# A change to a kernel

A Trainium2 kernel in raw Bass. Each change is traced through the code before it is run; then its result is given, and at the end why.

## The inputs

From the reference program:

~~~python
D_MODEL = 1024
BATCH = 1
SEQ = 512
DEPTH = 2
GRID_W = 64
CTX_LEN = 256
EPS = 1e-6
N_BRANCH = 4
BR_W = 512
CONV_K = 31
RET_HEADS = 4
RET_DIM = BR_W // RET_HEADS
MLSTM_HEADS = 4
MLSTM_DIM = BR_W // MLSTM_HEADS
MLSTM_CONV_K = 3
MLSTM_GATES = 4 * MLSTM_HEADS
ATTN_HEADS = 8
ATTN_KV_HEADS = 2
ATTN_DIM = BR_W // ATTN_HEADS
WINDOW = 128
BLOCK = 128
CHUNK = 128
ROPE_BASE = 10000.0
NEG_INIT = -1e30
PEER_HEADS = 8
PEER_KEYS = 128
PEER_EXPERTS = PEER_KEYS * PEER_KEYS
PEER_QDIM = 256
PEER_TOPK = 16
PEER_TOKENS = 128
CONV_IN = 2 * BR_W
RET_IN = 4 * BR_W
MLSTM_IN = 4 * BR_W + MLSTM_GATES
ATTN_IN = ATTN_HEADS * ATTN_DIM + 2 * ATTN_KV_HEADS * ATTN_DIM
GATE_IN = N_BRANCH * D_MODEL
IN_SPLITS = (CONV_IN, RET_IN, MLSTM_IN, ATTN_IN, GATE_IN)
P_IN = CONV_IN + RET_IN + MLSTM_IN + ATTN_IN + GATE_IN
kernel_name = "hybrid_gated_dit_peer_block"
~~~

The reference program's inputs, by name, type and shape:

~~~text
x: float32 [1, 512, 1024]
c: float32 [1, 1024]
ctx: float32 [1, 256, 1024]
c_ctx: float32 [1024]
mod_w: float32 [2, 1024, 6144]
mod_b: float32 [2, 6144]
norm1_g: float32 [2, 1024]
norm2_g: float32 [2, 1024]
w_in: float32 [2, 1024, 10000]
conv_w: float32 [2, 31, 512]
conv_b: float32 [2, 512]
conv_ln_g: float32 [2, 512]
conv_ln_b: float32 [2, 512]
ret_decay: float32 [2, 2, 4]
mlstm_conv_w: float32 [2, 3, 1024]
mlstm_conv_b: float32 [2, 1024]
mlstm_gate_b: float32 [2, 4, 4]
attn_sink: float32 [2, 8]
w_branch: float32 [2, 4, 512, 1024]
w_out: float32 [2, 1024, 1024]
peer_wq: float32 [2, 1024, 2048]
peer_keys: float32 [2, 2, 128, 128]
peer_u: float32 [2, 16384, 1024]
peer_v: float32 [2, 16384, 1024]
final_g: float32 [1024]
~~~

## The kernel

This version passes the check below. Parts that the changes do not touch are left out, as marked.

~~~python
from contextlib import ExitStack
from typing import NamedTuple
import numpy as np
import concourse.bass as bass
from concourse import mybir
P = 128
D = 1024
KD = D // P
CTX, LAT = 256, 512
TOK = CTX + LAT
NB = TOK // P
CB = CTX // P
DEPTH = 2
GRID_W = 64
BR = 512
BB = BR // P
NH = 4
TAPS = 31
AH, AD, AKV = 8, 64, 2
EPS = 1e-6
NEG = -1e30
HEADS, TOPK, KEYS = 8, 16, 128
# ... lines 23 to 32 left out
W = 256
# ... lines 34 to 36 left out
RING = 4
COLS = 4
MOD_RING = 4
MOD_K = KD // 2
MOD_GROUPS = 6 * D // W // COLS
MOD_NOW = [(0, 0), (0, 1)]
MOD_LATER = [(l, g) for l in range(2) for g in range(MOD_GROUPS) if (l, g) not in MOD_NOW]
LATER_RING = 3
# ... lines 45 to 59 left out
C0, L0 = Pass("c0", 0, 0, CTX, True), Pass("l0", 0, CTX, LAT, True)
C1, L1 = Pass("c1", 1, 0, CTX, False), Pass("l1", 1, CTX, LAT, True)
PASSES = (C0, L0, C1, L1)
def blocks_of(p):
    return list(range(p.t0 // P, (p.t0 + p.n) // P))
# ... lines 65 to 88 left out
    buffer, before = {}, {}
    for call in (PC0, PL0, PL1):
        last, reader = call.first + len(call.blocks) - 1, {}
        for it in range(call.first, last + 2):
# ... lines 93 to 112 left out
    parts, at = [], 0
# ... lines 114 to 149 left out
NCONST = sum(n for _, n in CONST.values())
# ... lines 151 to 155 left out
NPAR = _at
# ... lines 157 to 174 left out
        self.nc, self.ctx, self.known = nc, ctx, known
# ... lines 176 to 181 left out
    def done(self, ins, sem, step=None, by=1):
# ... lines 183 to 187 left out
    def at(self, *step):
        sem, value = self.known[step] if self.known else ("first_building", 1)
        return self.sem(sem), value
    def mark(self, step, sem):
        self.sem(sem)
        self.marks[step] = (sem, self.count[sem])
# ... lines 194 to 216 left out
    for _ in range(n):
# ... lines 218 to 240 left out
    for _ in range(5):
# ... lines 242 to 256 left out
def build(nc, ins, out, known):
    ctx = ExitStack()
    with ctx:
        fl = Flow(nc, ctx, known)
        at = fl.at
        SIZE = 53100
# ... lines 263 to 269 left out
        banks = [ctx.enter_context(nc.psum_tensor(f"bank{i}", [P, 512], F32)) for i in range(8)]
        CT, PR, SM = take(NCONST), take(NPAR), take(640)
        WR = take(RING * KD * W)
        HT = take(KD * LAT)
# ... lines 274 to 279 left out
        GR = take(8 * D)
        low0, low1 = top[0] - (SLOTS * 32 + NSCORE + W + 2 * D + 3336 + 10 * D), top[0]
        MA = take(SIZE - top[0])
        MAN = MA.shape[1]
        WRr = WR.rearrange("p (r n) -> p r n", r=RING)
        def const(name):
            at, n = CONST[name]
            return CT[:, at:at + n]
        def par(name):
            at, n = PAR[name]
            return PR[:, at:at + n]
# ... lines 291 to 296 left out
        SIL = small(KD * 2)
        SC1, SH1 = small(2 * KD), small(2 * KD)
        LG, KDEC, CDEC, QDEC = small(8), small(8), small(8), small(8)
        SINK = small(AH)
        GB = small(2)
        SSQ, RSQ, RSB = small(NB), small(NB), small(NB)
        T8 = [small(8) for _ in range(3)]
        AW = [small(4) for _ in range(4)]
        KEYT = small(2 * KEYS)
# ... lines 306 to 311 left out
        ident = const("ident")
# ... lines 313 to 333 left out
        def HTk(p):
            return HT[:, 0:KD * p.n].rearrange("p (k t) -> p k t", k=KD)
        def YS(p, i):
            return MA[:, i * BB * LAT:i * BB * LAT + BB * p.n].rearrange("p (b t) -> p b t", b=BB)
        def norm_rows(p, x):
            return norm_work()[0][:, x % 2, :]
        def norm_work():
            x, xn, sq = lay(0, 2 * D, 2 * D, D)
            return rows4(x, 2), rows4(xn, 2), sq
        def conv_work(p):
# ... lines 344 to 346 left out
            if p.t0:
                cp, sg = lay(5 * D, BB * (p.n + TAPS - 1), 2 * p.n)
                sq, rs = lay(5 * D + BB * (p.n + TAPS - 1) + 2 * p.n, BB * p.n, p.n)
                return rows4(cp, BB), rows4(sg, 2), rows4(sq, BB), rs
            cp, sg, sq, rs = lay(MAN - (BB * (p.n + TAPS - 1) + 7 * p.n), BB * (p.n + TAPS - 1), 2 * p.n, BB * p.n, p.n)
# ... lines 352 to 381 left out
        def mls_work(p, h=0):
            nb = p.n // P
            base = 3 * BB * LAT if p.out else 0
            if woven(p):
                early = 2 * p.n, 2 * p.n, nb * 2 * E1, nb * 2 * E1, nb * 2 * P, p.n, p.n, p.n, p.n, p.n, KD * P
                pads = 2 * (p.n + 2), 2 * (p.n + 2)
                if p is C0:
                    k0, k1, v0, v1, cols, m, ra, rf, rb, rw, gw, p0, p1 = lay(4 * BB * LAT, *early, *pads)
                    c_, yc = GR_TOP[:, 0:8 * E1], GR_TOP[:, 8 * E1:12 * E1]
                    (y, es), (kw,) = lay_odd(1, nb * W, 2 * W), lay_odd(2, 2 * W)
                else:
                    k0, k1, v0, v1, cols, m, ra, rf, rb, rw, gw = lay_low(RET_LOW, *early)
                    c_, y, es, kw, yc, p0, p1 = lay(4 * BB * LAT, 2 * 2 * 2 * E1, nb * W, 2 * W, 2 * W, 2 * 2 * E1, *pads)
# ... lines 395 to 463 left out
        PLAN = []
# ... lines 465 to 481 left out
        def whole(src, k=KD):
# ... lines 483 to 488 left out
        MODS = len(PLAN)
        LATER_PLAN = [("mod", l, g, half) for l, g in MOD_LATER for half in range(KD // MOD_K)]
        def later_slot(name):
            x, size = LATER_PLAN.index(name) % LATER_RING, MOD_K * COLS * W
            return LATER[:, x * size:(x + 1) * size].rearrange("p (k n) -> p k n", k=MOD_K)
        for p in PASSES:
# ... lines 495 to 525 left out
            for f in range(len(halves_of(p))):
# ... lines 527 to 537 left out
                        plan_gate(l, pn, f, j, i)
                        plan_branch(l, pn, f, j, i)
                for j in range(D // WIDE):
                    plan_wide(("out", pn, f, j), ins["w_out"][l], j * WIDE)
                for g in range(HEADS // 2):
# ... lines 543 to 552 stand in the diff
        MR, MB = GR[:, 0:MODW], GR[:, MODW:2 * MODW]
        class Thread:
            def __init__(self, eng, name):
                self.eng, self.name, self.sem, self.stg = eng, name, None, None
            def part(self, part):
                self.sem = f"{part}_{self.name}"
                fl.sem(self.sem)
            def finish(self):
                if self.stg is not None:
# ... lines 562 to 570 left out
            def step(self, *step):
                fl.count[self.sem] += 1
                if step:
                    fl.marks[step] = (self.sem, fl.count[self.sem])
                return fl.sem(self.sem), 1
            def latest(self, but=0):
                return fl.sem(self.sem), fl.count[self.sem] - but
# ... lines 578 to 592 left out
        def bank_of(name):
            return banks[banks_of[name]]
        @block.tensor
        def _(eng):
            mn, pr = Thread(eng, "tensor"), Thread(eng, "tensor")
            md = Thread(eng, "tensor")
            mm = nc.tensor.matmul
            def turn(dst, src, eye):
                return nc.tensor.transpose(dst, src, eye)
            def bank(name, ring=None):
                if ring is None:
                    x = taken["next"] % taken["banks"]
                    taken["next"] = x + 1
                else:
                    x = BESIDE[ring][taken[ring] % len(BESIDE[ring])]
                    taken[ring] += 1
                banks_of[name] = x
                if x in last_in:
                    eng.wait_ge(*at("read", last_in[x]))
                last_in[x] = name
                return banks[x]
            def share_banks(n):
                taken["banks"] = n
            def weight(name, k=KD):
                n = SLOT[name]
                eng.wait_ge(*at("loaded", name))
                return WRr[:, n % RING, 0:k * W].rearrange("p (k n) -> p k n", k=k)
            def weight_wide(name):
                n = SLOT[name]
                eng.wait_ge(*at("loaded", name))
                return WRr[:, n % RING, :].rearrange("p (k n) -> p k n", k=QK)
            def used(name):
                fl.mark(("used", name), mn.sem)
# ... lines 626 to 636 left out
            def tokens(tag, p, h, t, c0, n):
# ... lines 638 to 642 left out
                if t == p.n // P - 1:
                    used((tag, p.name, h))
                return n / 256 * 3.5
            def rotate(tag, p, m, perm, src):
                b = bank((tag + "_rot", p.name, m))
                eng.wait_ge(*at(tag + "_raw", p.name, m))
                mm(b[:, 0:p.n], const(perm), src, start=True, stop=True).then_inc(*mn.step("full", (tag + "_rot", p.name, m)))
                return 0.9
            def mod():
# ... lines 652 to 659 stand in the diff
                    name = ("mod", l, g, half)
                    eng.wait_ge(*at("loaded", name))
                    w = mod_slot(SLOT[name]) if (l, g) in MOD_NOW else later_slot(name)
                    for k in range(half * MOD_K, (half + 1) * MOD_K):
                        for j in range(COLS):
                            i = mm(b[32 * j:32 * j + 2, 0:W], SIL[:, 2 * k:2 * k + 2], w[:, k % MOD_K, j * W:(j + 1) * W],
                                   start=(k == 0), stop=(k == KD - 1), tile_position=(0, 32 * j))
                    i.then_inc(*th.step())
                    fl.mark(("used", name), th.sem)
                fl.mark(("full", ("mod", l, g)), th.sem)
            def mod_later():
                for l, g in MOD_LATER:
                    mod_group(md, l, g)
# ... lines 673 to 678 stand in the diff
                for x in range(x0, x1):
                    t = blocks_of(p)[x]
                    for half in range(2):
                        b = bank(("xT", p.name, t, half))
                        eng.wait_ge(*at("xn", p.name, t))
                        for k in range(4):
                            kk = half * 4 + k
                            i = turn(b[:, k * P:(k + 1) * P], xn[:, x % 2, kk * P:(kk + 1) * P], ident)
                        i.then_inc(*mn.step("full", ("xT", p.name, t, half)))
                    yield 2.2
                yield 0.1
# ... lines 690 to 710 left out
            def rest(p):
                eng.wait_ge(*at("end", "vector", "peer1"))
                yield from norm_blocks(p, p.n // P - 1, p.n // P)
                for half in range(2):
                    eng.wait_ge(*at("read", ("xT", p.name, blocks_of(p)[-1], half)))
# ... lines 716 to 732 left out
            def conv_end(p):
                _, _, sq, _ = conv_work(p)
# ... lines 735 to 741 left out
            def ret(p, h):
                if h == 0 or not woven(p):
                    mn.stage((f"ret{h}", p.name))
                R = ret_work(p, h)
# ... lines 746 to 961 left out
                    fl.mark(("full", ("as", pn, t, f, 0)), mn.sem)
# ... lines 963 to 1047 left out
            def outp(p, f):
                mn.stage((f"out{f}", p.name))
                pn = p.name
                def transposed(x, t):
                    for half in range(2):
                        b = bank(("hT", pn, t, half))
                        eng.wait_ge(*at("h2", pn, t))
                        for k in range(4):
                            kk = half * 4 + k
# ... lines 1057 to 1114 left out
            def turned(th, name, src, ready, at_col):
# ... lines 1116 to 1119 left out
                nc.tensor.transpose(banks[5][:, at_col:at_col + P], src, ident).then_inc(*th.step("full", name))
# ... lines 1121 to 1177 left out
                yield from weave(mls_scan(p, 1), attn_in(p), u["attn_in"] / u["scan"])
                yield from weave(attn_mix(p), merge_part(p, 0, merge_parts(p, 0)[0]), u["merge"] / u["attn_mix"])
                yield from tail(p, 0)
            def tail(p, f):
# ... lines 1182 to 1189 stand in the diff
            fl.marks[("cost", "c0")] = costs
            pr.part("peer0")
            share_banks(BANKS)
            side, costs = peer(PC0), []
            side_by_side("l0", mixer(L0), side, ROUTE + 3 * SLOTS, 1.0, costs)
            fl.marks[("cost", "l0")] = costs
            for _ in side:
                pass
# ... lines 1198 to 1224 left out
        def _(eng):
# ... lines 1226 to 1228 left out
            def rope(tag, p, m, cos, sin, raw, dst):
                eng.wait_ge(*at("full", (tag + "_rot", p.name, m)))
                b = bank_of((tag + "_rot", p.name, m))
                v.tensor_tensor(dst, raw, const(cos), ALU.mult).then_inc(*mn.step())
                eng.wait_ge(*mn.latest())
                v.tensor_tensor(raw, b[:, 0:p.n], const(sin), ALU.mult).then_inc(*mn.step("read", (tag + "_rot", p.name, m)))
                eng.wait_ge(*mn.latest())
# ... lines 1236 to 1246 stand in the diff
                for j in range(COLS):
                    v.tensor_tensor(mod_rows(MR, j, l)[:, g, :], b[32 * j:32 * j + 2, 0:W], mod_rows(MB, j, l)[:, g, :],
                                    ALU.add).then_inc(*th.step("read", ("mod", l, g)))
            def mod_later():
                for l, g in MOD_LATER:
                    mod_group(md, l, g)
                    if g == MOD_GROUPS - 1:
                        fl.mark(("mod_rows", l, 1), md.sem)
                    yield 0
# ... lines 1256 to 1295 stand in the diff
                v.memset(conv_work(p)[0], 0.0).then_inc(*mn.step())
                eng.wait_ge(*mn.latest())
                yield from conv_part(p, 0)
            def opening(p):
                yield from norm(p)
                yield from conv(p)
            def rest(p):
                yield from norm_blocks(p, p.n // P - 1, p.n // P)
# ... lines 1304 to 1349 left out
            def conv_taps(p, h, part, size=8):
                cp, cw, cb, y = conv_work(p)[0], par("conv_w"), par("conv_b"), YS(p, 0)
                eng.wait_ge(*at("conv_glu", p.name, h, len(token_parts(p)) - 1))
                for j in range(size * part, min(size * part + size, TAPS)):
                    for m in (2 * h, 2 * h + 1):
# ... lines 1355 to 1358 left out
                        else:
                            eng.wait_ge(*mn.latest(1 if j % size else 0))
# ... lines 1361 to 1371 left out
            def conv_end(p):
                pn = p.name
                rs, y = conv_work(p)[3], YS(p, 0)
# ... lines 1375 to 1377 left out
                    v.tensor_tensor(y[:, m, :], y[:, m, :], b[:, 0:p.n], ALU.subtract).then_inc(*mn.step("read", ("conv", "mean", pn)))
# ... lines 1379 to 1386 left out
            def ret(p, h):
# ... lines 1388 to 1390 left out
                for tag in ("rk", "rv", "rq"):
# ... lines 1392 to 1394 left out
                    elif tag == "rk" or p.out:
# ... lines 1396 to 1398 left out
                        if p.t0:
                            for m in range(2):
                                dst = R["K"][:, m, :] if tag == "rk" else YS(p, 1)[:, 2 * h + m, :]
# ... lines 1402 to 1419 left out
            def ret_scan(p, h):
# ... lines 1421 to 1423 left out
                for u in range(nb + 1):
# ... lines 1425 to 1442 left out
                    if u == nb:
# ... lines 1444 to 1447 left out
                        for n in range(nb):
                            for d in range(2):
# ... lines 1450 to 1455 left out
                                for x in range(2):
                                    v.scalar_tensor_tensor(new[:, x * P:(x + 1) * P], old[:, x * P:(x + 1) * P],
                                                           CDEC[:, 4 * d + 2 * h + x:4 * d + 2 * h + x + 1],
                                                           new[:, x * P:(x + 1) * P], ALU.mult, ALU.add).then_inc(*mn.step())
# ... lines 1460 to 1489 left out
                        fl.mark(("read", ("rB", pn, h, c)), mn.sem)
# ... lines 1491 to 1500 left out
            def rows(p):
# ... lines 1502 to 1506 left out
                eng.wait_ge(*mn.latest())
                eng.wait_ge(*at("loaded", ("mgate", pn, 0)))
                src = WRr[:, SLOT[("mgate", pn, 0)] % RING, 0:KD * 16].rearrange("p (k n) -> p k n", k=KD)
                for qd, kind in enumerate((0, 2, 1, 3)):
# ... lines 1511 to 1517 stand in the diff
                v.tensor_scalar(A_[0:64, :], b[0:64, 0:p.n], GB[0:64, 0:1], None, ALU.add).then_inc(*mn.step())
                v.tensor_scalar(F_[0:64, :], b[64:128, 0:p.n], GB[64:128, 1:2], None, ALU.add).then_inc(*mn.step("read", ("mgate", pn)))
                eng.wait_ge(*mn.latest())
                v.scalar_tensor_tensor(B[0:64, :], F_[0:64, :], -1.0, F_[0:64, :], ALU.mult, ALU.max).then_inc(*mn.step("mabs", pn))
# ... lines 1522 to 1524 left out
                v.tensor_tensor(F_[0:64, :], F_[0:64, :], B[0:64, :], ALU.subtract).then_inc(*mn.step())
# ... lines 1526 to 1539 left out
                v.tensor_tensor(A_[0:64, :], A_[0:64, :], B[0:64, :], ALU.subtract).then_inc(*mn.step())
# ... lines 1541 to 1544 left out
                for n in range(nb):
# ... lines 1546 to 1555 left out
                    for d in range(2):
# ... lines 1557 to 1560 left out
                        v.tensor_tensor(M0[q, n + 1:n + 2], MM[q, e:e + 1], B[q, e:e + 1], ALU.add).then_inc(*mn.step())
                        v.tensor_scalar(WP[q, s], MM[q, s], M0[q, n:n + 1], -1.0, ALU.subtract, ALU.mult).then_inc(*mn.step())
                        v.tensor_scalar(F_[q, s], A_[q, s], MM[q, e:e + 1], None, ALU.subtract).then_inc(*mn.step())
                    eng.wait_ge(*mn.latest())
                v.tensor_tensor(B[0:64, :], B[0:64, :], MM[0:64, :], ALU.add).then_inc(*mn.step("mrowlogs", pn))
# ... lines 1566 to 1577 left out
            def mls(p, h):
# ... lines 1579 to 1586 left out
                def taps(tag, m):
                    ch = 2 * h + m + (BB if tag == "mk" else 0)
                    dst = M["K"][:, m, :] if tag == "mk" else YS(p, 2)[:, 2 * h + m, :]
# ... lines 1590 to 1614 left out
            def mls_scan(p, h):
# ... lines 1616 to 1622 left out
                for u in range(len(steps) + 4):
# ... lines 1624 to 1647 left out
                    if 1 <= u <= len(steps):
# ... lines 1649 to 1667 left out
                            fl.mark(("read", ("mAB", pn, h, d, c, x)), mn.sem)
                        if p.out:
# ... lines 1670 to 1678 left out
                            for x in range(2):
                                dst = M["y"][:, c, x * P:(x + 1) * P]
# ... lines 1681 to 1789 left out
                            v.scalar_tensor_tensor(acc, g, 1.0, b[:, :], ALU.add, ALU.mult).then_inc(*mn.step("read", ("branch", pn, f, j, i_, q)))
                        else:
                            v.scalar_tensor_tensor(g, g, 1.0, b[:, :], ALU.add, ALU.mult).then_inc(*mn.step("read", ("branch", pn, f, j, i_, q)))
# ... lines 1793 to 1910 left out
                fl.mark(("read", ("idxT", it)), r.sem)
# ... lines 1912 to 2094 left out
            for x in range(4):
# ... lines 2096 to 2100 left out
                v.tensor_scalar(RSQ[:, t:t + 1], SSQ[:, t:t + 1], 1.0 / D, EPS, ALU.mult, ALU.add).then_inc(*mn.step())
                eng.wait_ge(*mn.latest())
                v.reciprocal(RSQ[:, t:t + 1], RSQ[:, t:t + 1]).then_inc(*mn.step("rsq3", t))
                eng.wait_ge(*at("rs3", t))
                v.scalar_tensor_tensor(XF[:, x, :], XF[:, x, :], RSB[:, t:t + 1], FG, ALU.mult, ALU.mult).then_inc(*mn.step("result", t))
            mn.finish()
        @block.scalar
        def _(eng):
            mn, pr = Thread(eng, "scalar"), Thread(eng, "scalar")
            act = nc.scalar.activation
            def dma(dst, src, sem, step=None):
# ... lines 2112 to 2155 stand in the diff
                yield from conv_part(p, 0)
            def opening(p):
                yield from norm(p)
                yield from conv(p)
            def rest(p):
                yield from norm_blocks(p, p.n // P - 1, p.n // P)
# ... lines 2162 to 2176 left out
                                fl.mark(("read", (tag, pn, 2 * h + m, part)), mn.sem)
# ... lines 2178 to 2194 left out
                                fl.mark(("read", (tag, pn, 2 * h + m)), mn.sem)
# ... lines 2196 to 2204 left out
            def conv_end(p):
                pn = p.name
                _, _, sq, rs = conv_work(p)
                y = YS(p, 0)
                eng.wait_ge(*at("conv_centred", pn))
                for m in range(BB):
                    act(sq[:, m, :], y[:, m, :], ACT.Square).then_inc(*mn.step("conv_var", pn))
# ... lines 2212 to 2214 left out
                act(rs, b[:, 0:p.n], ACT.Sqrt, bias=EPSC).then_inc(*mn.step("conv_root", pn))
                fl.mark(("read", ("conv", "var", pn)), mn.sem)
# ... lines 2217 to 2221 left out
            def ret(p, h):
# ... lines 2223 to 2225 left out
                for tag in ("rk", "rv", "rq"):
# ... lines 2227 to 2231 left out
                    elif tag == "rk" or p.out:
                        scale = float(P) ** -0.5 if tag == "rk" else 1.0
                        for m in range(2):
# ... lines 2235 to 2238 left out
                            if p.t0:
                                if tag == "rq":
                                    eng.wait_ge(*at("rk_roped", pn, c))
                                dst = R["raw"][:, m, :]
                            else:
                                dst = R["K"][:, m, :] if tag == "rk" else YS(p, 1)[:, c, :]
                            act(dst, b[:, 0:p.n], ACT.Copy, scale=scale).then_inc(*mn.step(tag + "_raw", pn, c))
                            fl.mark(("read", (tag, pn, c)), mn.sem)
# ... lines 2247 to 2256 left out
                        fl.mark(("read", ("rg", pn, 2 * h + m)), mn.sem)
                        yield 0
            def ret_scan(p, h):
# ... lines 2260 to 2272 left out
                for u in range(nb + 1):
                    if u:
# ... lines 2275 to 2277 left out
                        for d in next_dirs(p, c):
                            dst = R["sa"][:, c + 1, :] if d == 0 else R["sb"][:, c, :]
                            act(dst, b[:, d * W:(d + 1) * W], ACT.Copy).then_inc(*mn.step("rstate_moved", pn, h, c))
                        fl.mark(("read", ("rS", pn, h, c)), mn.sem)
# ... lines 2282 to 2298 left out
                        fl.mark(("read", ("rA", pn, h, c)), mn.sem)
# ... lines 2300 to 2308 left out
                        fl.mark(("read", ("ryT", pn, h, c)), mn.sem)
# ... lines 2310 to 2329 left out
            def mls(p, h):
# ... lines 2331 to 2341 left out
                    fl.mark(("read", (tag, pn, c)), mn.sem)
                def gated(tag, m):
                    dst = M["K"][:, m, :] if tag == "mk" else YS(p, 2)[:, 2 * h + m, :]
# ... lines 2345 to 2366 left out
                        fl.mark(("read", ("mo", pn, 2 * h + m)), mn.sem)
# ... lines 2368 to 2373 left out
            def mls_scan(p, h):
# ... lines 2375 to 2384 left out
                for u in range(len(steps) + 4):
                    if p.out and u < len(steps):
# ... lines 2387 to 2391 left out
                        for x in range(2):
                            r = 32 * d + 2 * h + x
                            act(M["es"][:, d, x * P:(x + 1) * P], b[:, x * P:(x + 1) * P], ACT.Exp, scale=-1.0,
                                bias=M["cols"][:, c, 0, r:r + 1]).then_inc(*mn.step("mexp", pn, h, d, c))
# ... lines 2396 to 2429 left out
            def attn_in(p):
# ... lines 2431 to 2436 left out
                dst = A["raw"][:, 0, :] if p.t0 else A["K"][:, 0:CTX]
                act(dst, bank_of(("ak", pn, 0))[:, 0:p.n], ACT.Copy).then_inc(*mn.step("ak_raw", pn, 0))
                fl.mark(("read", ("ak", pn, 0)), mn.sem)
# ... lines 2440 to 2465 left out
                        fl.mark(("read", ("aq", pn, c)), mn.sem)
# ... lines 2467 to 2543 left out
                        fl.mark(("read", ("gate", pn, f, j, i_, "pair", q)), mn.sem)
# ... lines 2545 to 2600 left out
                    fl.mark(("read", ("score", pn, t, g)), mn.sem)
# ... lines 2602 to 2609 left out
            def peer(call):
# ... lines 2611 to 2623 left out
                    fl.mark(("read", ("wT", it)), pr.sem)
# ... lines 2625 to 2635 left out
                def x_in(it):
# ... lines 2637 to 2742 left out
            for x in range(4):
# ... lines 2744 to 2748 left out
                act(SQX, XF[:, x, :], ACT.Square, accum_out=SSQ[:, t:t + 1]).then_inc(*mn.step("ssq3", t))
                eng.wait_ge(*at("rsq3", t))
                act(RSB[:, t:t + 1], RSQ[:, t:t + 1], ACT.Sqrt).then_inc(*mn.step("rs3", t))
            mn.finish()
        @block.gpsimd
        def _(eng):
            fl.done(nc.gpsimd.memset(EPSC, EPS), "eps_set", ("eps",))
            fl.done(nc.gpsimd.memset(GB, 0.0), "gb_zero", ("gb_zero",))
            def dma(dst, src, sem, step=None):
                fl.done(eng.dma_start(dst, src), sem, step, by=16)
            for l in range(DEPTH):
                bias = ins["mod_b"][l:l + 1, :].to_broadcast([2, 6 * D]).rearrange("s (g j n) -> j s g n", g=MOD_GROUPS, j=COLS)
                for j in range(COLS):
                    dma(mod_rows(MB, j, l), bias[j], "mod_bias_loaded", ("mod_b",))
            def rows_stored(l, g0, g1, part):
                eng.wait_ge(*at("mod_rows", l, part))
# ... lines 2765 to 2773 stand in the diff
                dma(later_slot(name), mod_weights(*name[1:]), f"later_loaded{n % LATER_RING}", ("loaded", name))
                if n >= LATER_RING and LATER_PLAN[n - LATER_RING] == ("mod", 0, MOD_GROUPS - 1, 1):
                    rows_stored(0, len(MOD_NOW), MOD_GROUPS, 1)
            rows_stored(1, 0, MOD_GROUPS, 1)
            for l in range(DEPTH):
                eng.wait_ge(*at("mod_stored", l, 1))
            utab, vtab = ins["peer_u"], ins["peer_v"]
            def gathers(call):
# ... lines 2782 to 2795 left out
                for it in range(call.first, last + 2):
# ... lines 2797 to 2799 left out
                    for n in range(SLOTS):
                        if it == call.first + 1 and call is not PC0 and n == 4:
                            for e in ENG:
                                eng.wait_ge(*at("end", e, ("query1", "l0" if call is PL0 else "l1")))
# ... lines 2804 to 2812 left out
                            gather("v", it - 1, n)
            for call in (PC0, PL0, PL1):
                gathers(call)
        @block.sync
# ... lines 2817 to 2830 stand in the diff
                dma(KEYT, ins["keysT"][l], "layer_loaded")
                for kind, p0 in ((0, 0), (2, 32)):
                    dma(GB[p0:p0 + 4, 0:1], ins["mlstm_gate_b"][l, kind].rearrange("(h o) -> h o", o=1), "layer_loaded")
                    dma(GB[64 + p0:64 + p0 + 4, 1:2], ins["mlstm_gate_b"][l, kind + 1].rearrange("(h o) -> h o", o=1), "layer_loaded")
                for s in range(2):
                    for dst, part in ((SH1, 0), (SC1, 1)):
# ... lines 2837 to 2843 stand in the diff
                return ins["ctx"][0, t * P:(t + 1) * P, :] if t < CB else ins["x"][0, t * P - CTX:(t + 1) * P - CTX, :]
            def scores_left(pn, x0):
                if pn in CALLS:
# ... lines 2847 to 2852 stand in the diff
                if p.t0 == 0:
                    layer_vectors(p.l)
                for x, t in enumerate(blocks_of(p)):
                    if p.l:
                        eng.wait_ge(*at("x_stored", t))
                    if x >= 2:
                        eng.wait_ge(*at("xn", p.name, t - 2))
                    dma(norm_rows(p, x), x_source(p.l, t), f"x_in{x % 2}", ("x_in", p.name, t))
            def out_rows(p, f):
# ... lines 2862 to 2871 left out
                if f == 0:
                    eng.wait_ge(*at("mod_stored", p.l, 1))
                    for dst, part in ((GA, 2), (SC2, 4), (SH2, 3)):
                        dma(dst, in_pieces(modr[p.l, s:s + 1, part * D:(part + 1) * D].to_broadcast([P, D])), "out_rows")
                    dma(G2, in_pieces(ins["norm2_g"][p.l:p.l + 1, :].to_broadcast([P, D])), "out_rows", ("out_rows", p.name))
            starts = {[n for n, _ in PLAN if n[1] == p.name][RING - 1]: p for p in PASSES}
            for n, (name, parts) in enumerate(PLAN):
                if n < MODS:
                    if n >= MOD_RING:
                        eng.wait_ge(*at("used", PLAN[n - MOD_RING][0]))
                    for dst, src in parts:
# ... lines 2883 to 2889 stand in the diff
                if name in starts:
                    rows_in(starts[name])
                if name[0] == "out" and name[3:] == ((1, 1) if name[2] == 0 else (0, 0)):
                    out_rows([p for p in PASSES if p.name == name[1]][0], name[2])
            for e in ENG:
                eng.wait_ge(*at("end", e, ("query1", "l1")))
            scores_left("l1", 2)
# ... lines 2897 to 2911 left out
def program(nc, ins, out, known):
    scratch = {"x_rows": nc.dram_tensor("x_rows", (NB, P, D), F32).ap(),
               "h2_rows": nc.dram_tensor("h2_rows", (10, P, D), F32).ap(),
               "score_rows": nc.dram_tensor("score_rows", (10, P, NSCORE), F32).ap(),
               "ret_state": nc.dram_tensor("ret_state", (DEPTH, 2, 2, P, W), F32).ap(),
               "mls_state": nc.dram_tensor("mls_state", (DEPTH, 2, 2, P, 2 * E1), F32).ap(),
               "attn_kv": nc.dram_tensor("attn_kv", (DEPTH, P, 2 * CTX), F32).ap(),
               "mod_rows": nc.dram_tensor("mod_rows", (DEPTH, 2, 6 * D), F32).ap()}
    return build(nc, {**ins, **scratch}, out, known)
def _arrays(i):
# ... lines 2922 to 2925 left out
    params = np.stack([np.concatenate([chan(f["norm1_g"][l]), chan(f["conv_w"][l]), chan(f["conv_b"][l]),
# ... lines 2927 to 2937 left out
def kernel(**inputs):
# ... lines 2939 to 2942 left out
    for _ in range(2):
        nc = bacc.Bacc("TRN2", target_bir_lowering=False, num_devices=1)
        ins = {k: nc.dram_tensor(f"in_{k}", a.shape, F32, kind="ExternalInput").ap() for k, a in arrays.items()}
# ... lines 2946 to 2949 left out
~~~

## The check

Each version is built for the chip and then run in the instruction-level simulator with its race detector on. The run must end, and the outputs must be finite and agree with the reference within bounds. A version can fail by a data race, a semaphore race, a deadlock, NaN or inf, wrong values, a read of memory that it has not written, or a refusal by the build. The simulator fills memory that was never written with NaN and refuses most reads of bytes that still belong to an earlier tile.

## Change 1, to the kernel above

~~~diff
--- before.py
+++ after.py
@@ -543,10 +543,9 @@
                     plan_wide(("wq", pn, f, g), ins["peer_wq"][l], g * WIDE)
         SLOT = {name: n for n, (name, _) in enumerate(PLAN)}
         def mod_slot(n):
-            n, size = n % MOD_RING, MOD_K * COLS * W
-            a = WR if n < MOD_RING // 2 else MA
-            n %= MOD_RING // 2
-            return a[:, n * size:(n + 1) * size].rearrange("p (k n) -> p k n", k=MOD_K)
+            size = MOD_K * COLS * W
+            a, x = ((WR, size), (MA, 5 * D), (MA, 5 * D + size), (HT, 0))[n % MOD_RING]
+            return a[:, x:x + size].rearrange("p (k n) -> p k n", k=MOD_K)
         def mod_rows(a, j, l):
             return a[32 * j:32 * j + 2, l * MOD_GROUPS * W:(l + 1) * MOD_GROUPS * W].rearrange("p (g n) -> p g n", g=MOD_GROUPS)
         MODW = DEPTH * MOD_GROUPS * W
@@ -652,8 +651,18 @@
                 mn.stage(("mod", "mod"))
                 eng.wait_ge(*at("params"))
                 eng.wait_ge(*at("silu_c"))
-                for l, g in MOD_NOW:
-                    mod_group(mn, l, g)
+                (l0, g0), (l1, g1) = MOD_NOW
+                mod_group(mn, l0, g0)
+                for _ in norm_blocks(C0, 0, C0.n // P):
+                    pass
+                mod_group(mn, l1, g1)
+                b = bank(("shift_scale",))
+                eng.wait_ge(*at("mod_rows", 0, 0))
+                for g in range(2):
+                    for m in range(2):
+                        i = mm(b[:, (2 * g + m) * 8:(2 * g + m + 1) * 8], MR[:, g * W + m * P:g * W + (m + 1) * P],
+                               ident.rearrange("p (j r) -> p j r", j=COLS)[:, :, 0:2], start=True, stop=True)
+                i.then_inc(*mn.step("full", ("shift_scale",)))
             def mod_group(th, l, g):
                 b = bank(("mod", l, g), None if (l, g) in MOD_NOW else "mod")
                 for half in range(KD // MOD_K):
@@ -673,6 +682,10 @@
                     yield 0.1
             def norm(p):
                 mn.stage(("norm", p.name))
+                if p is C0:
+                    for _ in range(p.n // P + 1):
+                        yield 0.1
+                    return
                 yield from norm_blocks(p, 0, token_parts(p)[0][1] // P)
             def norm_blocks(p, x0, x1):
                 _, xn, _ = norm_work()
@@ -1182,8 +1195,8 @@
                 yield from merge(p, f)
                 yield from outp(p, f)
                 yield from query(p, f)
+            share_banks(len(banks) - 1)
             mod()
-            share_banks(len(banks) - 1)
             md.part("later")
             costs = []
             side_by_side("c0", mixer(C0), mod_later(), len(MOD_LATER), 0.6, costs)
@@ -1236,11 +1249,24 @@
                 v.tensor_tensor(dst, dst, raw, ALU.add).then_inc(*mn.step(tag + "_roped", p.name, m))
             def mod():
                 mn.stage(("mod", "mod"))
-                eng.wait_ge(*at("params"))
+                eng.wait_ge(*at("layer", 0))
+                v.memset(MR[:, 0:2 * W], 0.0).then_inc(*mn.step())
+                decays(0)
+                for x in range(C0.n // P):
+                    row_scaled(C0, x)
                 eng.wait_ge(*at("mod_b"))
+                eng.wait_ge(*mn.latest())
                 for l, g in MOD_NOW:
                     mod_group(mn, l, g)
                 fl.mark(("mod_rows", 0, 0), mn.sem)
+                eng.wait_ge(*at("full", ("shift_scale",)))
+                b = bank_of(("shift_scale",))[:, 0:32].rearrange("p (g m j s) -> p g s j m", g=2, m=2, j=COLS)
+                for s in range(2):
+                    at_s, gain = slice(s * KD, (s + 1) * KD), par("n1g").rearrange("p (j m) -> p j m", m=2)
+                    v.tensor_copy(SH1[:, at_s].rearrange("p (j m) -> p j m", m=2), b[:, 0, s]).then_inc(*mn.step())
+                    v.scalar_tensor_tensor(SC1[:, at_s].rearrange("p (j m) -> p j m", m=2), b[:, 1, s], 1.0, gain, ALU.add, ALU.mult)\
+                        .then_inc(*mn.step("read", ("shift_scale",)))
+                fl.mark(("sc1", 0), mn.sem)
             def mod_group(th, l, g):
                 eng.wait_ge(*at("full", ("mod", l, g)))
                 b = bank_of(("mod", l, g))
@@ -1256,40 +1282,51 @@
             def norm(p):
                 mn.stage(("norm", p.name))
                 l, pn = p.l, p.name
+                if p is C0:
+                    for x in range(p.n // P):
+                        scaled_shifted(p, x)
+                        yield 0
+                    yield 0
+                    return
                 if p.t0 == 0:
                     eng.wait_ge(*at("layer", l))
                     for s in range(2):
                         v.scalar_tensor_tensor(SC1[:, s * KD:(s + 1) * KD], SC1[:, s * KD:(s + 1) * KD], 1.0,
                                                par("n1g"), ALU.add, ALU.mult).then_inc(*mn.step())
                     fl.mark(("sc1", l), mn.sem)
-                    v.scalar_tensor_tensor(T8[0], LG, -1.0, LG, ALU.mult, ALU.max).then_inc(*mn.step("rabs", l))
-                    v.tensor_scalar(LG, LG, 0.0, None, ALU.min).then_inc(*mn.step())
-                    eng.wait_ge(*mn.latest())
-                    eng.wait_ge(*at("rln", l))
-                    v.tensor_tensor(LG, LG, T8[2], ALU.subtract).then_inc(*mn.step("lg", l))
+                    decays(l)
                 yield from norm_blocks(p, 0, token_parts(p)[0][1] // P)
+            def decays(l):
+                v.scalar_tensor_tensor(T8[0], LG, -1.0, LG, ALU.mult, ALU.max).then_inc(*mn.step("rabs", l))
+                v.tensor_scalar(LG, LG, 0.0, None, ALU.min).then_inc(*mn.step())
+                eng.wait_ge(*mn.latest())
+                eng.wait_ge(*at("rln", l))
+                v.tensor_tensor(LG, LG, T8[2], ALU.subtract).then_inc(*mn.step("lg", l))
+            def row_scaled(p, x):
+                pn, t, xn = p.name, blocks_of(p)[x], norm_work()[1]
+                eng.wait_ge(*at("ssq", pn, t))
+                v.tensor_scalar(RSQ[:, t:t + 1], SSQ[:, t:t + 1], 1.0 / D, EPS, ALU.mult, ALU.add).then_inc(*mn.step())
+                eng.wait_ge(*mn.latest())
+                v.reciprocal(RSQ[:, t:t + 1], RSQ[:, t:t + 1]).then_inc(*mn.step("rsq", pn, t))
+                eng.wait_ge(*at("rs", pn, t))
+                if x >= 2:
+                    eng.wait_ge(*at("full", ("xT", pn, t - 2, 1)))
+                v.tensor_scalar(xn[:, x % 2, :], norm_rows(p, x), RSB[:, t:t + 1], None, ALU.mult).then_inc(*mn.step("xn", pn, t))
+            def scaled_shifted(p, x):
+                pn, t, s = p.name, blocks_of(p)[x], 0 if p.t0 else 1
+                eng.wait_ge(*at("full", ("xT", pn, t, 1)))
+                b = bank_of(("xT", pn, t, 1))
+                for k in range(4):
+                    kk = 4 + k
+                    v.tensor_scalar(HTk(p)[:, kk, x * P:(x + 1) * P], b[:, k * P:(k + 1) * P],
+                                    SC1[:, s * KD + kk:s * KD + kk + 1], SH1[:, s * KD + kk:s * KD + kk + 1],
+                                    ALU.mult, ALU.add).then_inc(*mn.step("read", ("xT", pn, t, 1)))
             def norm_blocks(p, x0, x1):
-                pn, xn, s = p.name, norm_work()[1], 0 if p.t0 else 1
                 for x in range(x0, x1 + 1):
                     if x < x1:
-                        t = blocks_of(p)[x]
-                        eng.wait_ge(*at("ssq", pn, t))
-                        v.tensor_scalar(RSQ[:, t:t + 1], SSQ[:, t:t + 1], 1.0 / D, EPS, ALU.mult, ALU.add).then_inc(*mn.step())
-                        eng.wait_ge(*mn.latest())
-                        v.reciprocal(RSQ[:, t:t + 1], RSQ[:, t:t + 1]).then_inc(*mn.step("rsq", pn, t))
-                        eng.wait_ge(*at("rs", pn, t))
-                        if x >= 2:
-                            eng.wait_ge(*at("full", ("xT", pn, t - 2, 1)))
-                        v.tensor_scalar(xn[:, x % 2, :], norm_rows(p, x), RSB[:, t:t + 1], None, ALU.mult).then_inc(*mn.step("xn", pn, t))
+                        row_scaled(p, x)
                     if x > x0:
-                        t = blocks_of(p)[x - 1]
-                        eng.wait_ge(*at("full", ("xT", pn, t, 1)))
-                        b = bank_of(("xT", pn, t, 1))
-                        for k in range(4):
-                            kk = 4 + k
-                            v.tensor_scalar(HTk(p)[:, kk, (x - 1) * P:x * P], b[:, k * P:(k + 1) * P],
-                                            SC1[:, s * KD + kk:s * KD + kk + 1], SH1[:, s * KD + kk:s * KD + kk + 1],
-                                            ALU.mult, ALU.add).then_inc(*mn.step("read", ("xT", pn, t, 1)))
+                        scaled_shifted(p, x - 1)
                     yield 0
             def conv(p):
                 mn.stage(("conv", p.name))
@@ -1511,7 +1548,7 @@
                     v.tensor_copy(M["gw"][:, :, 32 * qd:32 * qd + 4], src[:, :, 4 * kind:4 * kind + 4]).then_inc(*mn.step())
                 fl.mark(("gw", pn), mn.sem)
                 fl.mark(("used", ("mgate", pn, 0)), mn.sem)
-                eng.wait_ge(*at("gate_bias", l))
+                eng.wait_ge(*at("layer", l))
                 A_, F_, B, MM, WP = (M[x] for x in ("a", "f", "b", "m", "wp"))
                 eng.wait_ge(*at("full", ("mgate", pn)))
                 b = bank_of(("mgate", pn))
@@ -2112,44 +2149,68 @@
                 fl.done(eng.dma_start(dst, src), sem, step, by=16)
             def mod():
                 mn.stage(("mod", "mod"))
+                for x, t in enumerate(blocks_of(C0)):
+                    dma(norm_rows(C0, x), ins["ctx"][0, t * P:(t + 1) * P, :], f"x_in{x}", ("x_in", "c0", t))
+                eng.wait_ge(*at("gb_zero"))
+                dma(PR, ins["params"][0], "layer_loaded")
+                dma(LG, ins["ret_decay"][0].rearrange("(o d) h -> o (d h)", o=1).to_broadcast([P, 8]), "layer_loaded")
+                dma(SINK, ins["attn_sink"][0:1, :].to_broadcast([P, AH]), "layer_loaded")
+                dma(KEYT, ins["keysT"][0], "layer_loaded")
+                for kind, p0 in ((0, 0), (2, 32)):
+                    dma(GB[p0:p0 + 4, 0:1], ins["mlstm_gate_b"][0, kind].rearrange("(h o) -> h o", o=1), "layer_loaded")
+                    dma(GB[64 + p0:64 + p0 + 4, 1:2], ins["mlstm_gate_b"][0, kind + 1].rearrange("(h o) -> h o", o=1), "layer_loaded")
+                fl.mark(("layer", 0), "layer_loaded")
                 eng.wait_ge(*at("eps"))
+                eng.wait_ge(*at("cvec"))
+                act(SIL, SIL, ACT.Silu).then_inc(*mn.step("silu_c"))
                 eng.wait_ge(*at("params"))
-                act(SIL, SIL, ACT.Silu).then_inc(*mn.step("silu_c"))
-                eng.wait_ge(*mn.latest())
+                decays(0)
+                for x in range(C0.n // P):
+                    row_size(C0, x)
             def norm(p):
                 mn.stage(("norm", p.name))
-                l = p.l
+                if p is C0:
+                    for x in range(p.n // P):
+                        scaled_shifted(p, x)
+                        yield 0
+                    yield 0
+                    return
                 if p.t0 == 0:
-                    eng.wait_ge(*at("rabs", l))
-                    act(T8[1], T8[0], ACT.Exp, scale=-1.0).then_inc(*mn.step())
-                    eng.wait_ge(*mn.latest())
-                    act(T8[2], T8[1], ACT.Ln, bias=1.0).then_inc(*mn.step("rln", l))
-                    eng.wait_ge(*at("lg", l))
-                    for d in range(2):
-                        act(KDEC[:, 4 * d:4 * d + 4], LG[:, 4 * d:4 * d + 4], ACT.Exp,
-                            scale=const("coldown" if d == 0 else "colup")).then_inc(*mn.step())
-                        act(QDEC[:, 4 * d:4 * d + 4], LG[:, 4 * d:4 * d + 4], ACT.Exp,
-                            scale=const("colup1" if d == 0 else "coldown1")).then_inc(*mn.step())
-                    act(CDEC, LG, ACT.Exp, scale=float(P)).then_inc(*mn.step())
+                    decays(p.l)
                 yield from norm_blocks(p, 0, token_parts(p)[0][1] // P)
+            def decays(l):
+                eng.wait_ge(*at("rabs", l))
+                act(T8[1], T8[0], ACT.Exp, scale=-1.0).then_inc(*mn.step())
+                eng.wait_ge(*mn.latest())
+                act(T8[2], T8[1], ACT.Ln, bias=1.0).then_inc(*mn.step("rln", l))
+                eng.wait_ge(*at("lg", l))
+                for d in range(2):
+                    act(KDEC[:, 4 * d:4 * d + 4], LG[:, 4 * d:4 * d + 4], ACT.Exp,
+                        scale=const("coldown" if d == 0 else "colup")).then_inc(*mn.step())
+                    act(QDEC[:, 4 * d:4 * d + 4], LG[:, 4 * d:4 * d + 4], ACT.Exp,
+                        scale=const("colup1" if d == 0 else "coldown1")).then_inc(*mn.step())
+                act(CDEC, LG, ACT.Exp, scale=float(P)).then_inc(*mn.step())
+            def row_size(p, x):
+                pn, t, sq = p.name, blocks_of(p)[x], norm_work()[2]
+                eng.wait_ge(*at("x_in", pn, t))
+                act(sq, norm_rows(p, x), ACT.Square, accum_out=SSQ[:, t:t + 1]).then_inc(*mn.step("ssq", pn, t))
+                eng.wait_ge(*at("rsq", pn, t))
+                act(RSB[:, t:t + 1], RSQ[:, t:t + 1], ACT.Sqrt).then_inc(*mn.step("rs", pn, t))
+            def scaled_shifted(p, x):
+                pn, t, s = p.name, blocks_of(p)[x], 0 if p.t0 else 1
+                eng.wait_ge(*at("full", ("xT", pn, t, 0)))
+                b = bank_of(("xT", pn, t, 0))
+                eng.wait_ge(*at("sc1", p.l))
+                for k in range(4):
+                    act(HTk(p)[:, k, x * P:(x + 1) * P], b[:, k * P:(k + 1) * P], ACT.Identity,
+                        bias=SH1[:, s * KD + k:s * KD + k + 1], scale=SC1[:, s * KD + k:s * KD + k + 1])\
+                        .then_inc(*mn.step("read", ("xT", pn, t, 0)))
             def norm_blocks(p, x0, x1):
-                pn, s, l, sq = p.name, 0 if p.t0 else 1, p.l, norm_work()[2]
                 for x in range(x0, x1 + 1):
                     if x < x1:
-                        t = blocks_of(p)[x]
-                        eng.wait_ge(*at("x_in", pn, t))
-                        act(sq, norm_rows(p, x), ACT.Square, accum_out=SSQ[:, t:t + 1]).then_inc(*mn.step("ssq", pn, t))
-                        eng.wait_ge(*at("rsq", pn, t))
-                        act(RSB[:, t:t + 1], RSQ[:, t:t + 1], ACT.Sqrt).then_inc(*mn.step("rs", pn, t))
+                        row_size(p, x)
                     if x > x0:
-                        t = blocks_of(p)[x - 1]
-                        eng.wait_ge(*at("full", ("xT", pn, t, 0)))
-                        b = bank_of(("xT", pn, t, 0))
-                        eng.wait_ge(*at("sc1", l))
-                        for k in range(4):
-                            act(HTk(p)[:, k, (x - 1) * P:x * P], b[:, k * P:(k + 1) * P], ACT.Identity,
-                                bias=SH1[:, s * KD + k:s * KD + k + 1], scale=SC1[:, s * KD + k:s * KD + k + 1])\
-                                .then_inc(*mn.step("read", ("xT", pn, t, 0)))
+                        scaled_shifted(p, x - 1)
                     yield 0
             def conv(p):
                 mn.stage(("conv", p.name))
@@ -2765,9 +2826,8 @@
                 rows = modr[l].rearrange("s (g j n) -> j s g n", g=MOD_GROUPS, j=COLS)
                 for j in range(COLS):
                     dma(rows[j][:, g0:g1], mod_rows(MR, j, l)[:, g0:g1], f"mod_rows_stored{l}", ("mod_stored", l, part))
+            eng.wait_ge(*at("loaded", PLAN[MODS - 1][0]))
             for n in range(len(LATER_PLAN)):
-                if n == LATER_RING:
-                    rows_stored(0, 0, len(MOD_NOW), 0)
                 if n >= LATER_RING:
                     eng.wait_ge(*at("used", LATER_PLAN[n - LATER_RING]))
                 name = LATER_PLAN[n]
@@ -2817,14 +2877,12 @@
         def _(eng):
             def dma(dst, src, sem, step=None, slow=False):
                 fl.done(eng.dma_start(dst, src, allow_slow_non_contiguous=slow), sem, step, by=16)
-            dma(CT, ins["consts"], "params_loaded")
-            dma(SIL, ins["cvec"], "params_loaded")
-            fl.mark(("params",), "params_loaded")
+            dma(SIL, ins["cvec"], "cvec_loaded", ("cvec",))
+            dma(CT, ins["consts"], "params_loaded", ("params",))
             def before(p):
                 return STAGES[STAGES.index(("norm", p.name)) - 1]
             def layer_vectors(l):
-                eng.wait_ge(*at("mod_stored", l, l))
-                eng.wait_ge(*at("gb_zero"))
+                eng.wait_ge(*at("mod_stored", l, 1))
                 dma(PR, ins["params"][l], "layer_loaded")
                 dma(LG, ins["ret_decay"][l].rearrange("(o d) h -> o (d h)", o=1).to_broadcast([P, 8]), "layer_loaded")
                 dma(SINK, ins["attn_sink"][l:l + 1, :].to_broadcast([P, AH]), "layer_loaded")
@@ -2837,7 +2895,6 @@
                         dma(dst[:, s * KD:(s + 1) * KD], modr[l, s, part * D:(part + 1) * D].rearrange("(k p) -> p k", p=P),
                             "layer_loaded", slow=True)
                 fl.mark(("layer", l), "layer_loaded")
-                fl.mark(("gate_bias", l), "layer_loaded")
             def x_source(l, t):
                 if l:
                     return xd[t]
@@ -2847,6 +2904,8 @@
                     for it in range(CALLS[pn].first + x0, CALLS[pn].first + len(CALLS[pn].blocks)):
                         eng.wait_ge(*at("score_stored", it))
             def rows_in(p):
+                if p is C0:
+                    return
                 for e in ENG:
                     eng.wait_ge(*at("end", e, before(p)))
                 scores_left(before(p)[1], 1)
@@ -2883,7 +2942,10 @@
                         dma(dst(mod_slot(n)), src, f"weights_loaded{n % MOD_RING}")
                     fl.mark(("loaded", name), f"weights_loaded{n % MOD_RING}")
                     continue
-                eng.wait_ge(*at("used", PLAN[max(n - RING, MODS - 1)][0]))
+                if n >= MODS + RING:
+                    eng.wait_ge(*at("used", PLAN[n - RING][0]))
+                elif n >= MODS + RING // 2:
+                    eng.wait_ge(*at("used", PLAN[0][0]))
                 for dst, src in parts:
                     dma(dst(WRr[:, n % RING, :]), src, f"weights_loaded{n % RING}")
                 fl.mark(("loaded", name), f"weights_loaded{n % RING}")
~~~

### Trace

1. Hunks in order.
 - `mod_slot`: four slots of 4096 floats: WR from 4096, MA from 5D and from 5D+4096, HT from 0.
 - Tensor `mod`: C0 norm transposes between the two groups, then a `shift_scale` bank of matmuls over MR with ident. Tensor `norm` returns early for C0. `share_banks` moves up.
 - Vector: MR memset, `decays`, `row_scaled`, SH1/SC1 out of PSUM; `scaled_shifted` split out; `gate_bias` becomes `layer`.
 - Scalar: issues C0 rows (`x_in0`, `x_in1`) and layer-0 vectors (`layer_loaded`); splits its norm likewise.
 - GpSimd: drops the early `rows_stored`, adds a wait on `("loaded", PLAN[MODS - 1][0])`.
 - Sync: `cvec_loaded` separate; `rows_in(C0)` returns; the wait before a weight load is replaced by two conditional ones.

2. Slot bytes. MOD_K=4, COLS=4, W=256 give size 4096 floats. WR is 4·8·256 = 8192, so mod slot 0 covers 4096:8192, which is weight ring slots 2 and 3 (2048 each). HT is 8·512 = 4096, exactly mod slot 3. `lay(0, 2*D, 2*D, D)` ends at 5D, and the MA slots begin at 5D: no overlap with C0's x, xn, sq, taking `lay` to count from its base.

3. Weight loads. MODS is 4 (two groups, two halves). n=4 and n=5 go to ring slots 0 and 1, bytes 0:4096 of WR, which no mod slot now uses. n=6 and n=7 go to slots 2 and 3 and wait for `("used", PLAN[0][0])`, the only reader there. n=8 waits for `PLAN[4]` used. The data side closes.

4. HT against the transposed rows. Could `scaled_shifted` write HT[0:2048] while the tensor engine still reads mod half 3 there? Scalar waits for `("sc1", 0)`, marked on vector after `("full", ("shift_scale",))`. That matmul increments the same `mn` semaphore after the last `mod_group`. Vector makes the same wait in `mod` before `norm`. The order holds.

5. The shift/scale algebra. MR rows are 32j+s; the ident columns taken are 32j+0 and 32j+1. Output column is (2g+m)·8 + 2j + s, matching `"p (g m j s) -> p g s j m"`. Channel j·256 + m·128 + p gives k = 2j+m, matching the SH1 view `"p (j m)"`. The four matmuls each use `start=True` on disjoint columns and never accumulate further, so the cleared written-bits cost nothing. MR[:, 0:512] is zeroed on all 128 partitions before the adds, with `mn.latest` waited, so no NaN enters the K=128 product. One PSUM input per vector instruction.

6. Startup cycles. Vector waits for `layer 0`, issued by scalar after `gb_zero`, which depends on nothing. Scalar runs Silu after `cvec`, then `decays(0)`: `rabs` from vector, `rln` back, `lg` back. Then rows: `ssq`, `rsq`, `rs`, `xn`. Tensor does group 0, then transposes on `xn`, then group 1; vector does both `row_scaled` calls before its `mod_group`. `shift_scale` waits `("mod_rows", 0, 0)`, produced by vector after both groups. No cycle appears.

7. `layer_loaded`. Layer 0 comes from the scalar queue, layer 1 from sync after `mod_stored 1,1` and the end waits in `rows_in` on the preceding stage of every engine. The two phases are separated. `x_in0`/`x_in1` each carry one C0 DMA; L0 reuses them after its end waits.

8. Semaphores of the weight loads. Mod loads use `f"weights_loaded{n % MOD_RING}"` and weight loads `f"weights_loaded{n % RING}"`, both with modulus 4. So n=0 and n=4 share `weights_loaded0`, n=1 and n=5 share `weights_loaded1`, n=2 and n=6 `weights_loaded2`, n=3 and n=7 `weights_loaded3`. Formerly n=4 to 7 waited for `PLAN[max(n - RING, MODS - 1)]`, which is PLAN[3] used; that put every mod load and the tensor's waits on it behind the issue of n=4. Does anything still do so?

9. Sync's run now: SIL, CT, n=0 to 3 with no wait (n < MOD_RING), then n=4: `n >= MODS + RING` is 4 ≥ 8, false; `n >= MODS + RING // 2` is 4 ≥ 6, false. No wait. n=5 the same. `starts` names n=7 for C0 at the earliest, and `rows_in(C0)` returns anyway. So DMA 4 is issued while DMA 0 may be in flight, both adding 16 per part to `weights_loaded0`. Tensor's `eng.wait_ge(*at("loaded", name))` for `("mod", 0, 0, 0)` wants only DMA 0's count. Increments from DMA 4 can supply it.

10. Could issue on one queue order these? The Trainium skill's DMA page says completion is not FIFO per issuing engine, and that two DMAs in flight sharing one semaphore let a wait pass before the first has fully landed. It asks for one semaphore per in-flight slot. Here a physical slot (WR 0:2048) and another (WR 4096:8192) share one semaphore with no consumption between.

11. The later pairs. n=6 and n=7 wait for PLAN[0] used, which says nothing of n=2 or n=3 having landed. `weights_loaded2` and `weights_loaded3` are therefore shared the same way. GpSimd's new wait on PLAN[3] loaded sits on `weights_loaded3`, also open to n=7's increments.

12. Weighing. Addresses, algebra and startup order hold in the printed lines. The removed wait on PLAN[3] also kept the four load semaphores to one phase each, and nothing replaced that for n=4 to 7. The first wait exposed is tensor's on the first mod half. A detector that treats increments of two unordered DMAs as able to meet one wait should report it at the start of every run; the matching read of bytes still landing would follow from the same wait. The forecast is a semaphore race, with the doubt being whether one queue's DMAs count as ordered there.

Verdict before the run: it fails with a semaphore race (chance of passing: 23 in 100).

### Result

The version failed with a semaphore race.

~~~text
SemaphoreRace: PE (I-55) waits for semaphore $103 weights_loaded0 >= 16, which can be met by SP (I-42394) (incremented it to 16) and also by SP (I-42398) (incremented it to 32): on hardware the wait may pass after either.
~~~

## Why change 1 failed

Another version passed the same check. Against the failing version:

~~~diff
--- before.py
+++ after.py
@@ -2939,8 +2939,8 @@
                     if n >= MOD_RING:
                         eng.wait_ge(*at("used", PLAN[n - MOD_RING][0]))
                     for dst, src in parts:
-                        dma(dst(mod_slot(n)), src, f"weights_loaded{n % MOD_RING}")
-                    fl.mark(("loaded", name), f"weights_loaded{n % MOD_RING}")
+                        dma(dst(mod_slot(n)), src, f"mod_loaded{n % MOD_RING}")
+                    fl.mark(("loaded", name), f"mod_loaded{n % MOD_RING}")
                     continue
                 if n >= MODS + RING:
                     eng.wait_ge(*at("used", PLAN[n - RING][0]))
~~~

The deciding rule comes from the message: PE's wait on `weights_loaded0 >= 16` may be met by either of two SP DMAs, one raising it to 16 and one to 32.

Both loops in sync name that semaphore. Modulation loads use `f"weights_loaded{n % MOD_RING}"`, ring loads `f"weights_loaded{n % RING}"`, and both moduli are 4, so n=0 and n=4 share it. The removed wait, `PLAN[max(n - RING, MODS - 1)]`, held n=4 until the last modulation half had been used, hence until PE had passed its waits on all four. The new code waits only from `MODS + RING // 2`, which is 6, so n=4 is issued while n=0 may still be in flight. That the two instructions named are the n=0 and n=4 loads is likely; the thresholds 16 and 32 fit one DMA each.

The repair gives modulation loads their own `mod_loaded` semaphores, in both the `dma` line and the `fl.mark` line. With four modulation loads and four semaphores, each is incremented by one load only. That cures the sharing.

A chip could be harmed: the Trainium skill's DMA page reports stale reads on trn2 when two DMAs in flight share a semaphore, because early engine completions of the second fill the count. This kernel on a chip: not run.

The trace in hindsight. The forecast was right. Steps 8 to 10 decided it: equal moduli, no wait at n=4, and the page's rule on shared semaphores. The result settles step 12's doubt: the completions of loads on one queue are not taken as ordered.

Step 3's "bytes 0:4096 of WR" should say floats, the unit of step 2. Step 8's "behind the issue of n=4" should say ahead of it: the removed wait made n=4 come after PE's waits on the modulation loads. Neither slip touches the forecast.

Step 11's pairs n=2/n=6 and n=3/n=7 are not named by the message. The sharing there follows from the code, since `("used", PLAN[0][0])` orders neither n=2 nor n=3; the repair separates those too.

Step 2 rested on `lay`, whose lines are left out. Steps 6 and 7 leaned partly on left-out lines such as `stage`, and the passing version keeps what they examined.

To carry over. When a wait before DMA issue is loosened, list every semaphore the newly early DMAs increment and check whether each is ordered after every wait on that semaphore that does not count it, or after the increments which that wait counts; separate buffers do not separate a shared count.
